# A change to a kernel

A Trainium2 kernel in raw Bass. Each change is traced through the code before it is run; then its result is given, and at the end why.

## The inputs

From the reference program:

~~~python
D_MODEL = 1024
BATCH = 1
SEQ = 256
DEPTH = 1
CHUNK = 64
RNN_WIDTH = 1024
RNN_BLOCKS = 16
RNN_BLOCK_DIM = RNN_WIDTH // RNN_BLOCKS
CONV_WIDTH = 4
LRU_C = 8.0
FOX_HEADS = 16
FOX_HEAD_DIM = 64
FOX_WIDTH = FOX_HEADS * FOX_HEAD_DIM
QUERY_BLOCK = 128
N_BRANCHES = 2
IN_COLS = 2 * RNN_WIDTH + 3 * FOX_WIDTH + FOX_HEADS + N_BRANCHES * D_MODEL
N_EXPERTS = 32
TOP_K = 4
D_FF = 1024
SWIGLU_LIMIT = 7.0
SWIGLU_ALPHA = 1.702
RMS_EPS = 1e-6
kernel_name = "hybrid_rglru_fox_moe_block"
_drawn_inputs = setup_inputs
def setup_inputs(seed: int = 0) -> dict:
    key = jax.random.key(seed)
    ks = jax.random.split(key, 24)
    f32 = jnp.float32
    nrm = lambda k, shape, scale: jax.random.normal(k, shape, f32) * scale
    u = jax.random.uniform(ks[9], (RNN_WIDTH,), f32, 0.9, 0.999)
    sig_l = u ** (1.0 / LRU_C)
    lru_lambda = jnp.log(sig_l) - jnp.log1p(-sig_l)
    return {
        "x": nrm(ks[0], (BATCH, SEQ, D_MODEL), 1.0),
        "g_mix": 1.0 + nrm(ks[1], (D_MODEL,), 0.02),
        "w_in": nrm(ks[2], (D_MODEL, IN_COLS), D_MODEL ** -0.5),
        "conv_w": nrm(ks[3], (CONV_WIDTH, RNN_WIDTH), CONV_WIDTH ** -0.5),
        "conv_b": nrm(ks[4], (RNN_WIDTH,), 0.01),
        "w_rg": nrm(ks[5], (RNN_BLOCKS, RNN_BLOCK_DIM, RNN_BLOCK_DIM), RNN_BLOCK_DIM ** -0.5),
        "b_rg": nrm(ks[6], (RNN_WIDTH,), 0.01),
        "w_ig": nrm(ks[7], (RNN_BLOCKS, RNN_BLOCK_DIM, RNN_BLOCK_DIM), RNN_BLOCK_DIM ** -0.5),
        "b_ig": nrm(ks[8], (RNN_WIDTH,), 0.01),
        "lru_lambda": lru_lambda,
        "b_f": 2.0 + nrm(ks[10], (FOX_HEADS,), 0.1),
        "w_lru_out": nrm(ks[11], (RNN_WIDTH, D_MODEL), RNN_WIDTH ** -0.5),
        "w_fox_out": nrm(ks[12], (FOX_WIDTH, D_MODEL), FOX_WIDTH ** -0.5),
        "w_o": nrm(ks[13], (D_MODEL, D_MODEL), D_MODEL ** -0.5),
        "g_ffn": 1.0 + nrm(ks[14], (D_MODEL,), 0.02),
        "w_router": nrm(ks[15], (D_MODEL, N_EXPERTS), D_MODEL ** -0.5),
        "b_router": nrm(ks[16], (N_EXPERTS,), 0.01),
        "w_gate_up": nrm(ks[17], (N_EXPERTS, D_MODEL, 2 * D_FF), D_MODEL ** -0.5),
        "b_gate_up": nrm(ks[18], (N_EXPERTS, 2 * D_FF), 0.01),
        "w_down": nrm(ks[19], (N_EXPERTS, D_FF, D_MODEL), D_FF ** -0.5),
        "b_down": nrm(ks[20], (N_EXPERTS, D_MODEL), 0.01),
        "g_final": 1.0 + nrm(ks[21], (D_MODEL,), 0.02),
    }
def setup_inputs(seed=0):
    import zlib
    import numpy as np
    out = dict(_drawn_inputs(seed))
    spreads = {}
    factors = {'b_rg': 26.616, 'b_ig': 25.74, 'b_gate_up': 8.0, 'b_down': 8.0, 'g_final': 20.972}
    for name, (base, spread) in spreads.items():
        noise = np.random.default_rng([zlib.crc32(name.encode()), seed]).standard_normal(out[name].shape)
        drawn = base * np.exp(spread * noise) if base else spread * noise
        out[name] = __import__('jax').numpy.asarray(drawn.astype(out[name].dtype))
    for name, factor in factors.items():
        out[name] = (out[name] * factor).astype(out[name].dtype)
    return out
~~~

## The kernel

This version passes the check below. Parts that the changes do not touch are left out, as marked.

~~~python
import math
from contextlib import ExitStack
import numpy as np
import concourse.bass as bass
from concourse import mybir
F32 = mybir.dt.float32
F32R = mybir.dt.float32r
I32 = mybir.dt.int32
ALU = mybir.AluOpType
ACT = mybir.ActivationFunctionType
AX = mybir.AxisListType
P = 128
S, D = 256, 1024
TT = S // P
KT = D // P
HEADS, HD = 16, 64
N_EXP, TOP_K, FF = 32, 4, 1024
CONV = 4
RMS_EPS = 1e-6
LRU_C = 8.0
LIMIT, ALPHA = 7.0, 1.702
MASKED = -1e30
BIG = 3.0e38
CC = 256
CHUNK = 2048
MIX_RING = 5
SLOTS = 64
ROUNDS = S // SLOTS
PAIRS = N_EXP // 2
GU_CHUNKS, DN_CHUNKS = KT, KT // 2
EXP_CHUNKS = GU_CHUNKS + DN_CHUNKS
ALL_CHUNKS = N_EXP * EXP_CHUNKS
C_LRU, C_K, C_Q, C_V, C_LG, C_GL, C_GF, C_WL, C_WF, C_WO = (4 * i for i in range(10))
MIX_CHUNKS = 40
W_IN_COL = {C_LRU: 0, C_K: 3072, C_Q: 2048, C_V: 4096, C_LG: 1024, C_GL: 5136, C_GF: 6160}
F_COL = 5120
assert MIX_CHUNKS % MIX_RING == 0
def together(e0):
    return [(e, c) for lo, hi in ((0, GU_CHUNKS), (GU_CHUNKS, EXP_CHUNKS)) for e in (e0, e0 + 1) for c in range(lo, hi)]
ORDER = together(0) + [(e, c) for e in range(2, N_EXP - 2) for c in range(EXP_CHUNKS)] + together(N_EXP - 2)
PLACE = {ec: q for q, ec in enumerate(ORDER)}
SCRATCH = 1024
N_PLACES = 24
PAIR_AT = [0, 2, 4, 6, 8, 10, 20, 22, 12, 14, 16, 18]
# ... lines 45 to 52 stand in the diff
    for turn, h in enumerate(range(N_PLACES + SINGLES, QUAD_FROM, 2)):
        loads.append((h, 2, PAIR_AT[(turn + SINGLES // 2) % len(PAIR_AT)]))
    for turn, h in enumerate(range(QUAD_FROM, ALL_CHUNKS, 4)):
        p = QUAD_AT[turn % len(QUAD_AT)]
        if h < QUAD_TO:
            loads.append((h, 4, p))
        elif h < ALL_CHUNKS - 2 * DN_CHUNKS:
            loads += [(h, 2, p), (h + 2, 2, p + 2)]
# ... lines 61 to 81 stand in the diff
                 w_lru_out, w_fox_out, w_o, g_ffn, w_router, b_router, w_gate_up, b_gate_up,
                 w_down, b_down, g_final, out):
    ctx = ExitStack()
    with ctx:
        def sb(name, shape, dt=F32):
            return ctx.enter_context(nc.sbuf_tensor(name, shape, dt))
        def bank(name):
            return ctx.enter_context(nc.psum_tensor(name, [P, 512], F32))
        def sem(name):
            return ctx.enter_context(nc.semaphore(name))
        def alias(name, shape, dt, at):
            return nc.alloc_sbuf_tensor_at(name, shape, dt, offset=at)
        BUF = 4 * CHUNK
        PADDED = 4 * KT * (S + CONV - 1)
        slab_bytes = 26 * BUF + PADDED
        sb("slab", [P, slab_bytes // 4])
        where = [nc.sbuf_base - slab_bytes]
        def take(n=BUF):
            at = where[0]
            where[0] += n
            return at
        def room(name, n):
            sb(name, [P, n // 4])
            return nc.sbuf_base - n
        in_order = ["spare", "spare2", "spare3", "spare4", "spare5", "spare6", "spare7", "lg", "k", "v", "q", "att", "xc", "mix2",
                    "mix3", "whi0", "r", "i", "whi1", "mix4", "mix0", "hl", "mix1", "lp"]
        place_at = [take(PADDED if n == "lp" else BUF) for n in in_order]
        at = dict(zip(in_order, place_at))
        mix_at = [at[f"mix{i}"] for i in range(MIX_RING)]
        mix = [alias(f"mix{i}", [P, CHUNK], F32, at) for i, at in enumerate(mix_at)]
        whi_at = [at[f"whi{i}"] for i in range(2)]
        w_hi = [alias(f"w_hi{i}", [P, KT, CC], F32R, at) for i, at in enumerate(whi_at)]
        w_lo = [alias(f"w_lo{i}", [P, KT, CC], F32R, at) for i, at in enumerate(mix_at)]
        k_at, lg_at, q_at, v_at, hl_at, xc_at, lp_at = (at[n] for n in ("k", "lg", "q", "v", "hl", "xc", "lp"))
        hh_at, x_at = take(), take()
        x_sb = alias("x_sb", [P, TT, D], F32, x_at)
        hT_hi = alias("hT_hi", [P, KT, S], F32R, hh_at)
# ... lines 119 to 123 left out
        I = alias("I", [P, KT, S], F32, i_at)
# ... lines 125 to 137 left out
        bias = [alias(f"bias{i}", [P, 3 * P], F32, b) for i, b in enumerate((bias_at, probs_at + 2 * 4 * 2 * 3 * P))]
# ... lines 139 to 170 left out
        assert [place_at[p] for p in FIRST] == [at[n] for n in (
# ... lines 172 to 174 left out
        slot = [alias(f"slot{i}", [P, CHUNK], F32, p) for i, p in enumerate(place_at)]
        pairs = {i: alias(f"pair{i}", [P, 2 * CHUNK], F32, place_at[i]) for i in sorted({p for _, n, p in LOADS if n == 2})}
        quads = {i: alias(f"quad{i}", [P, 4 * CHUNK], F32, place_at[i]) for i in QUAD_AT}
        spill = 8
        yo = slot[YO_PLACE].rearrange("p (t d) -> p t d", t=TT)
        h2T_mid, h2T_tail = (alias(n, [P, 2, S], F32, gl_at + 4 * 512 * i) for i, n in enumerate(("h2T_mid", "h2T_tail")))
# ... lines 181 to 186 left out
        gfin_b = slot[GFIN_PLACE][:, 0:D]
        junk = [slot[GFIN_PLACE][:, D:2 * D], yo[:, 1, :]]
# ... lines 189 to 202 left out
        route_at = room("route", sum(4 * TT * w for _, w in widths))
        lg, rep, top8, msk, expw = (alias(n, [P, TT, w], F32, route_at + 4 * TT * sum(x for _, x in widths[:i]))
                                    for i, (n, w) in enumerate(widths))
# ... lines 206 to 212 left out
        nothing = stat[:, 68:69]
        pj = [bank("pj0"), bank("pj1")]
        acc_pair = [ctx.enter_context(nc.psum_tensor(n, [P, 1024], F32)) for n in ("s", "pt")]
        ps, (pt, po) = ([both[:, 0:512], both[:, 512:1024]] for both in acc_pair)
        ga, gb = bank("ga"), bank("gb")
        ob = [po, ga]
        gate_banks = [ps, [ga, gb]]
        v_banks = [[pj[0], po], [pj[1], gb]]
        xT_bank = [ps[0], ps[1], pt, po]
        acc = [[ps[0], ps[1]], [pt, po]]
        out_banks = [[pt, po], pj]
        sig_first, sig = ps[0], pj[0]
        quarter_bank = [ga, gb, ps[0], ps[1]]
        pos_at = [bank[:, 256:256 + N_EXP] for bank in (ga, pj[1])]
        mix_loaded = [sem(f"mix{i}_loaded") for i in range(MIX_RING)]
        loaded = [sem(f"slot{i}_loaded") for i in range(N_PLACES)]
        x_loaded = [sem(f"x{t}_loaded") for t in range(TT)]
        rows_loaded, gatew_loaded, small_loaded, late_loaded = (
            sem(n) for n in ("rows_loaded", "gatew_loaded", "small_loaded", "late_loaded"))
# ... lines 232 to 255 left out
        sumsq2, sumsq2_ready, rms2, combT_psum, combT_ready, h2T_psum, h2T_ready, router_psum, neg_top, exp_top, mask_ready, pos_psum = (
            sem(n) for n in ("sumsq2", "sumsq2_ready", "rms2", "combT_psum", "combT_ready", "h2T_psum", "h2T_ready", "router_psum", "neg_top",
# ... lines 258 to 264 left out
        selw_transposed, selwt_ready, act_transposed, actT_ready, y_ready, scattered = (
            sem(n) for n in ("selw_transposed", "selwt_ready", "act_transposed", "actT_ready", "y_ready",
# ... lines 267 to 279 left out
                pair, half = divmod(c - g, 2)
                col = W_IN_COL[g] + pair * 2 * CC
                return w_in[half * D // 2:(half + 1) * D // 2, col:col + 2 * CC].rearrange("(k p) n -> p k n", p=P)
            if g == C_WO:
                half, pair = divmod(c - g, 2)
                return w_o[half * D // 2:(half + 1) * D // 2, pair * 2 * CC:(pair + 1) * 2 * CC].rearrange("(k p) n -> p k n", p=P)
            if g in W_IN_COL:
                w, col = w_in, W_IN_COL[g] + (c - g) * CC
            else:
                w, col = {C_WL: w_lru_out, C_WF: w_fox_out, C_WO: w_o}[g], (c - g) * CC
            return w[:, col:col + CC].rearrange("(k p) n -> p k n", p=P)
        @block.sync
        def _(sp):
            for t in range(TT):
                sp.dma_start(x_sb[:, t, :], x[0, t * P:(t + 1) * P, :]).then_inc(x_loaded[t], 16)
            def load_src(e, c, n):
                if c < GU_CHUNKS:
                    rows, i0 = w_gate_up[bass.ds(e, 1), c // 4 * 4 * P:(c // 4 + 1) * 4 * P, :], c % 4
                else:
                    j, i0 = divmod(c - GU_CHUNKS, 2)
                    rows = w_down[bass.ds(e, 1), 4 * j * P:4 * (j + 1) * P, :]
                return rows.rearrange("e (p i) n -> p (e i n)", i=4)[:, i0 * CHUNK:(i0 + n) * CHUNK]
            free_after = {mix_at[i]: (lambda c=MIX_CHUNKS - MIX_RING + i: sp.wait_ge(chunk_done, c + 1)) for i in range(MIX_RING)}
            for name in ("spare", "spare2", "spare3", "spare4", "spare5", "spare6", "spare7"):
                free_after[at[name]] = lambda: None
            free_after[lg_at] = lambda: sp.wait_ge(ylru_ready, 1)
            free_after[k_at] = lambda: sp.wait_ge(s_psum, HEADS)
            free_after[probs_at] = lambda: sp.wait_ge(o_psum, HEADS)
            free_after[v_at] = lambda: sp.wait_ge(o_psum, HEADS)
            free_after[q_at] = lambda: (sp.wait_ge(o_hi_ready, 2), sp.wait_ge(o_lo_ready, 2))
            free_after[hl_at] = lambda: sp.wait_ge(chunk_done, C_WF + 4)
            free_after[lp_at] = lambda: sp.wait_ge(merged_ready, 5)
            free_after[xc_at] = lambda: (sp.wait_ge(m_hi_ready, 5), sp.wait_ge(m_lo_ready, 5))
            free_after[whi_at[0]] = lambda: sp.wait_ge(chunk_done, MIX_CHUNKS - 1)
            def load_expert(load):
                h, n, p = LOADS[load]
                e, c = ORDER[h]
                if AFTER[load] < 0:
# ... lines 318 to 329 stand in the diff
                sp.dma_start(bias[head % 2][:, :], decay_rows[head:head + 1, :].broadcast_to([P, 3 * P])).then_inc(bias_loaded[head % 2], 16)
            for c in range(MIX_CHUNKS):
                if c == 4:
                    sp.wait_ge(preset, 2)
                    sp.dma_start(wf[:, :, 0:HEADS], w_in[:, F_COL:F_COL + HEADS].rearrange("(k p) n -> p k n", p=P)).then_inc(small_loaded, 16)
                    sp.dma_start(bf[:, :], b_f.rearrange("(h a) -> h a", a=1)).then_inc(small_loaded, 16)
                    sp.dma_start(wr[:, :, :].rearrange("p (m i) n -> p m (i n)", i=4),
                                 w_router.rearrange("(m p i) n -> p m (i n)", p=P, i=4)).then_inc(small_loaded, 16)
                    sp.dma_start(brt[:, :], b_router.rearrange("(a n) -> a n", a=1).broadcast_to([P, N_EXP])).then_inc(small_loaded, 16)
                if c in EARLY:
                    load_expert(EARLY[c])
                if c >= MIX_RING:
                    sp.wait_ge(chunk_done, c - MIX_RING + 1)
                if c == 0:
                    for part, landed in enumerate((first_front, mix_loaded[0])):
                        ks = slice(part * KT // 2, (part + 1) * KT // 2)
                        sp.dma_start(mix[0].rearrange("p (k n) -> p k n", k=KT)[:, ks, :], mixer_chunk_src(0)[:, ks, :]).then_inc(landed, 16)
                    continue
                sp.dma_start(mix[c % MIX_RING].rearrange("p (k n) -> p k n", k=KT // 2 if c // 4 * 4 in (C_V, C_WO) else KT),
                             mixer_chunk_src(c)).then_inc(mix_loaded[c % MIX_RING], 16)
                if c == C_V + 3:
                    sp.wait_ge(cum_ready, 1)
                    sp.dma_start(decay_rows[:, 0:P], fz[:, 3, 0:P]).then_inc(decay_stored, 16)
                    sp.dma_start(decay_rows[:, P:], fz[:, 3, :]).then_inc(decay_stored, 16)
                    sp.wait_ge(decay_stored, 32)
                    load_bias(0)
                    load_bias(1)
                elif C_V + 5 <= c < C_V + 3 + HEADS:
                    load_bias(c - (C_V + 3))
                if c == 7:
                    for w, first in ((w_rg, 0), (w_ig, 1)):
                        heads = w.rearrange("(j two) i o -> two i j o", two=2)
                        for h in range(2):
                            o0 = HD * ((first + h) % 2)
                            sp.dma_start(gate_w[HD * h:HD * h + HD, :, o0:o0 + HD], heads[h]).then_inc(gatew_loaded, 16)
            load_expert(len(EARLY))
            sp.wait_ge(logits_ready, HEADS)
            for q in range(4):
                sp.dma_start(bgu[q * N_EXP:(q + 1) * N_EXP, :], b_gate_up[:, q * 512:(q + 1) * 512]).then_inc(late_loaded, 16)
            def load_halves(load, part):
                h, _, p = LOADS[load]
                cols = slice(part * CHUNK // 2, (part + 1) * CHUNK // 2)
                sp.dma_start(pairs[p][:, :].rearrange("p (c x) -> p c x", c=2)[:, :, cols],
                             load_src(*ORDER[h], 2).rearrange("p (c x) -> p c x", c=2)[:, :, cols]).then_inc(loaded[p], 16)
            for load in range(len(EARLY) + 1, BY_HALVES[0]):
                if place_at[LOADS[load][2]] == at["mix2"]:
                    sp.wait_ge(chunk_done, C_WO + 2)
                    load_halves(BY_HALVES[0], 0)
                load_expert(load)
            sp.wait_ge(half_chunk, 3)
            load_halves(BY_HALVES[2], 0)
            sp.wait_ge(chunk_done, MIX_CHUNKS)
            load_halves(BY_HALVES[0], 1)
            load_halves(BY_HALVES[2], 1)
            for load in range(BY_HALVES[-1] + 1, len(LOADS) - 1):
                if load == BDN_LOAD:
                    sp.wait_ge(selw_ready, 1)
                    for g in range(4):
                        sp.dma_start(bdn[g * N_EXP:(g + 1) * N_EXP, :], b_down[:, g * CC:(g + 1) * CC]).then_inc(late_loaded, 16)
                load_expert(load)
            h, _, p = LOADS[-1]
            sp.wait_ge(chunk_done, MIX_CHUNKS + AFTER[-1] + 1)
            for part, landed in enumerate((loaded[p], end_loaded)):
                cols = slice(part * CHUNK // 2, (part + 1) * CHUNK // 2)
                sp.dma_start(slot[p][:, cols], load_src(*ORDER[h], 1)[:, cols]).then_inc(landed, 16)
# ... lines 395 to 398 left out
            with sp.If(over > 0):
                sp.wait_ge(chunk_done, MIX_CHUNKS + ALL_CHUNKS)
                with sp.Fori(1, ROUNDS) as r:
                    with sp.Fori(0, N_EXP) as e:
                        for c in range(EXP_CHUNKS):
                            sp.wait_ge(chunk_done, r * ALL_CHUNKS + e * EXP_CHUNKS + (MIX_CHUNKS + c - EXP_CHUNKS + 1))
                            sp.dma_start(slot[spill + c][:, :], load_src(e, c, 1)).then_inc(loaded[spill + c], 16)
            sp.end_ifs()
            for n, (t, h) in enumerate(((0, 0), (0, 1), (1, 0))):
# ... lines 408 to 412 left out
        def _(g):
# ... lines 414 to 442 left out
            g.tensor_tensor(w_lo[0][:, KT // 2:, :], mix[0][:, CHUNK // 2:].rearrange("p (k n) -> p k n", k=KT // 2),
# ... lines 444 to 457 left out
        def _(act):
# ... lines 459 to 524 left out
            for part, ready in enumerate((second_hi_front, hi_ready)):
# ... lines 526 to 540 left out
            for c in range(KT):
# ... lines 542 to 555 left out
                for j in (c, c + 1):
                    act.wait_ge(gates_psum, j + 1)
                    for gates, b_at, first in ((R, V_BRG, 0), (I, V_BIG, 1)):
                        for h in range(2):
                            o0, rows_h = HD * ((first + h) % 2), slice(HD * h, HD * h + HD)
# ... lines 561 to 564 left out
            for s in range(HEADS + 2):
# ... lines 566 to 574 left out
                if s < HEADS:
                    act.wait_ge(logits_ready, s + 1)
                    for q, (lo, hi) in enumerate(((0, P), (P, 3 * P))):
# ... lines 578 to 659 left out
            def sigmoid_of(n, to=sig):
                act.wait_ge(gate_ready, n + 1)
                act.activation(to[:, :], gate, ACT.Sigmoid, scale=ALPHA).then_inc(sig_ready, 1)
            def actT_copy(n, to=actT, src=pj[0]):
                act.wait_ge(act_transposed, n + 1)
                act.activation(to, src[:, :].rearrange("p (j h s) -> p j h s", h=2, s=SLOTS), ACT.Identity).then_inc(actT_ready, 1)
            def selWT_copy(p, src=pj[1]):
                act.wait_ge(selw_transposed, p + 1)
                act.activation(selWT, src[:, :].rearrange("p (i n) -> p i n", i=2), ACT.Identity).then_inc(selwt_ready, 1)
            def Y_copy(n, chunks=None):
                act.wait_ge(chunk_done, n * EXP_CHUNKS + (MIX_CHUNKS + EXP_CHUNKS) if chunks is None else chunks)
# ... lines 671 to 690 left out
            for n in range(2, N_EXP - 1):
# ... lines 692 to 702 left out
                if n == COMB_AT:
                    act.wait_ge(combT_psum, 1)
                    act.activation(combT, pj[1][:, 0:S], ACT.Identity).then_inc(combT_ready, 1)
# ... lines 706 to 713 left out
            with act.If(over > 0):
                with act.Fori(1, ROUNDS) as r:
                    with act.Fori(0, PAIRS) as p:
# ... lines 717 to 727 left out
            act.end_ifs()
# ... lines 729 to 747 left out
        def _(dve):
# ... lines 749 to 803 left out
            def taps(c, first, last):
                dve.wait_ge(tap_ready, 2 * c + 2)
                for i in range(first, last + 1):
# ... lines 807 to 875 left out
            for s in range(HEADS + 2):
                if 1 <= s <= HEADS:
# ... lines 878 to 880 left out
                    for q, (lo, hi) in enumerate(((0, P), (P, 3 * P))):
# ... lines 882 to 888 left out
                if s < HEADS:
                    dve.wait_ge(bias_masked, s + 1)
                    dve.wait_ge(s_psum, s + 1)
                    link(v.tensor_tensor(L[:, s % 2, :], ps[s % 2][:, 0:3 * P], bias[s % 2][:, :], ALU.add))
# ... lines 893 to 960 left out
            def build_onehot(p):
                v.tensor_copy(onehot[:, :, :].rearrange("p (i h) s -> p i h s", i=2),
                              half_pick[:, bass.ds(p * 2, 2), :].unsqueeze(3).broadcast_to([P, 2, 2, SLOTS])).then_inc(onehot_ready, 1)
# ... lines 964 to 967 left out
            def add_residual(pair, t):
                return v.tensor_tensor(strips(pair, t).rearrange("q i n -> q n i"),
                                       x_sb[:, t, pair * 512:(pair + 1) * 512].rearrange("q (n i) -> q n i", i=4),
                                       out_banks[pair][t][:, :].rearrange("q (n i) -> q n i", i=4), ALU.add)
            dve.wait_ge(chunk_done, C_WO + 3)
            for t in range(TT):
                add_residual(0, t).then_inc(dve_evac, 1)
            def add_last(t):
                add_residual(1, t).then_inc(x2_last, 1)
# ... lines 977 to 1039 left out
            def build_sel_at(p, marks):
                v.tensor_tensor(sel, iota[:, :, :].unsqueeze(1).broadcast_to([P, TT, 2, SLOTS]),
                                pos[:, :, bass.ds(p * 2, 2)].unsqueeze(3).broadcast_to([P, TT, 2, SLOTS]),
# ... lines 1043 to 1046 left out
            def weigh_sel_at(p, marks):
                wide = [P, 2, 2, SLOTS]
                halves = [selW[:, t, :, :].rearrange("p i (u s) -> p i u s", u=2) for t in range(TT)]
                for t in range(TT):
                    v.tensor_tensor(halves[t], iota[:, :, :].unsqueeze(1).broadcast_to(wide),
                                    pos[:, t, bass.ds(p * 2, 2)].unsqueeze(2).unsqueeze(3).broadcast_to(wide),
                                    ALU.is_equal).then_inc(marked, 1)
                dve.wait_ge(marked, marks + 3)
                for t in range(TT):
                    ins = v.tensor_tensor(halves[t], halves[t],
                                          comb[:, t, bass.ds(p * 2, 2)].unsqueeze(2).unsqueeze(3).broadcast_to(wide), ALU.mult)
# ... lines 1058 to 1063 left out
            def glu_of(n, chunks=None, sig=sig):
                dve.wait_ge(chunk_done, n * EXP_CHUNKS + (MIX_CHUNKS + GU_CHUNKS) if chunks is None else chunks)
# ... lines 1066 to 1095 left out
            for n in range(N_EXP):
# ... lines 1097 to 1101 left out
                if n % 2 and p < PAIRS:
# ... lines 1103 to 1107 left out
                    dve.wait_ge(chunk_done, n * EXP_CHUNKS + (MIX_CHUNKS + GU_CHUNKS + 1))
# ... lines 1109 to 1114 left out
            with dve.If(over > 0):
                with dve.Fori(1, ROUNDS) as r:
# ... lines 1117 to 1119 left out
                    with dve.Fori(0, PAIRS) as p:
# ... lines 1121 to 1123 left out
                        dve.wait_ge(chunk_done, n * EXP_CHUNKS + MIX_CHUNKS)
# ... lines 1125 to 1131 left out
            dve.end_ifs()
# ... lines 1133 to 1156 left out
        def _(pe):
            mm = nc.tensor.matmul
            pe.wait_ge(ident_ready, 1)
            def stay_awake(count, to=pj[1]):
                for _ in range(count):
                    mm(to[:, 0:P], ident[:, :], ident[:, :], start=True, stop=True)
            stay_awake(8)
            pe.wait_ge(norm_loaded, 16)
            nc.tensor.transpose(gb[:, 0:KT], rows[V_GMIX:V_GMIX + KT, :], ident[0:KT, 0:KT]).then_inc(vec_psum, 1)
            stay_awake(8)
# ... lines 1167 to 1186 left out
            def v_chunk(c):
# ... lines 1188 to 1196 left out
                for t in range(TT):
                    for m in range(KT // 2):
# ... lines 1199 to 1201 left out
                        for n, (w, x_) in enumerate(((w_hi[b], hT_hi), (w_hi[b], hT_lo), (w_lo[r], hT_hi))):
# ... lines 1203 to 1206 left out
            def chunk(c):
# ... lines 1208 to 1213 left out
                for a, k in [(a, k) for a in range(2) for k in range(KT)]:
                    if a == 0 and k == KT // 2:
                        pe.wait_ge(lo_back_ready, c)
                    for n, (w, x_) in enumerate(((w_hi[b], a_hi), (w_hi[b], a_lo), (w_lo[r], a_hi))):
                        to = gb[:, 0:S] if c == C_WF + 3 and a else pj[b][:, a * S:(a + 1) * S]
                        last = mm(to, w[:, k, a * P:(a + 1) * P], x_[:, k, :], start=(k == 0 and n == 0), stop=(k == KT - 1 and n == 2))
# ... lines 1220 to 1222 left out
            def out_slice(c, t, m):
                half, pair = divmod(c - C_WO, 2)
                k, b, r = half * KT // 2 + m, c % 2, c % MIX_RING
                for n, (w, x_) in enumerate(((w_hi[b], y_hi), (w_hi[b], y_lo), (w_lo[r], y_hi))):
# ... lines 1227 to 1247 left out
            def first_chunk():
                front, rear = range(0, KT // 2), range(KT // 2, KT)
                def product(w, x_, k, first=False, end=False):
                    for a in range(2):
                        last = mm((pj[0], gb)[a][:, 0:S], w[0][:, k, a * P:(a + 1) * P], x_[:, k, :], start=first, stop=end)
# ... lines 1253 to 1256 left out
                for k in front:
                    if k % 2 == 0:
                        if k:
                            stay_awake(1, pj[1])
                        pe.wait_ge(hT_hi_ready, k // 2 + 1)
                    product(w_hi, hT_hi, k, first=(k == 0))
# ... lines 1263 to 1314 left out
            for s in range(HEADS + 2):
                if s < HEADS and s % 2 == 0:
# ... lines 1317 to 1323 left out
                    for q, (c0, n) in enumerate(((0, P), (P, 2 * P))):
                        for h in range(2):
                            r0 = HD * h
                            last = mm(ps[h][:, c0:c0 + n], Q[r0:r0 + HD, j, q * P:(q + 1) * P], K[r0:r0 + HD, j, 0:n],
# ... lines 1328 to 1369 left out
                        last = nc.tensor.transpose(acc[c // 2][c % 2][:, j * S + t * P:j * S + (t + 1) * P],
                                                   x2[:, t, (2 * c + j) * P:(2 * c + j + 1) * P], ident[:, :])
                last.then_inc(h2T_psum, 1)
            def route(c, t):
                for k in (2 * c, 2 * c + 1):
                    last = mm((ga, gb)[t][:, 0:N_EXP], h2T_at(k)[:, t * P:(t + 1) * P], wr[:, k, :], start=(k == 0),
                              stop=(k == KT - 1))
                return last
            def last_chunk():
                pe.wait_ge(hi_ready, MIX_CHUNKS - 1)
                pe.wait_ge(lo_front_ready, MIX_CHUNKS)
                for t in range(TT):
                    for m in range(KT // 2):
                        if t == 0 and m == KT // 4:
                            pe.wait_ge(lo_back_ready, MIX_CHUNKS - 1)
                        if t == 1 and m == 0:
                            x2_transpose(0)
                            x2_transpose(1)
                        if t == 1 and m == 1:
                            x2_transpose(2, (0,))
                            x2_transpose(3, (0,))
                        if t == 1 and m == KT // 2 - 1:
                            pe.wait_ge(h2T_ready, 2)
                            route(0, 0)
                            route(1, 0)
                            pe.wait_ge(h2T_ready, 3)
                            route(2, 0)
                            pe.wait_ge(h2T_last, 1)
                            route(3, 0).then_inc(router_psum, 1)
                        last = out_slice(MIX_CHUNKS - 1, t, m)
                        if m == (KT // 2 - 1, KT // 4 - 1)[t]:
                            last.then_inc(half_chunk, 1)
                last.then_inc(chunk_done, 1)
            for c in range(3):
                out_chunk(C_WO + c)
            pe.wait_ge(wr_ready, 1)
            pe.wait_ge(ri_ready, 4 * KT)
# ... lines 1407 to 1412 stand in the diff
            pe.wait_ge(mask_ready, 1)
            mm(pos_at[0], tri, msk[:, 0, :], start=True, stop=True).then_inc(pos_psum, 1)
            mm(pos_at[1], ones, msk[:, 0, :], start=True, stop=False)
            pe.wait_ge(h2T_ready, 4)
            route(2, 1)
            pe.wait_ge(h2T_last, 2)
            route(3, 1).then_inc(router_psum, 1)
            def transpose_max():
                pe.wait_ge(maxp_ready, 1)
                nc.tensor.transpose(po[0:1, 0:P], stat[:, 36:37], ident[:, :]).then_inc(maxT_psum, 1)
            def add_residual(t, h):
                mm(acc[t][h][:, :], ident[:, :], as_read(x2)[:, t, h, :, :].rearrange("q i n -> q n i"), start=False, stop=True,
                   skip_group_check=True)
            def gather_half(b):
                for k in range(b * KT // 2, (b + 1) * KT // 2):
                    for t in range(TT):
                        last = mm((ga, gb)[b][:, k % 4 * P:(k % 4 + 1) * P], x2[:, t, k * P:(k + 1) * P], sel[:, t, :, :],
                                  start=(t == 0), stop=(t == TT - 1))
                last.then_inc(gathered, 1)
            def gate_up_bias(i, start=True):
                for b in range(2):
                    half = slice(b * 2 * N_EXP, (b + 1) * 2 * N_EXP)
                    mm(pj[b][:, :], onehot[half, 2 * i:2 * i + 2, :].rearrange("p h s -> p (h s)"), bgu[half, :], start=start,
                       stop=False, skip_group_check=not start)
            def gate_up(i, chunk_at, first=False, rear=None, between=None):
                if not first:
                    gate_up_bias(i)
                for c in range(GU_CHUNKS):
                    w = chunk_at(c)
                    if between:
                        between(c)
                    if first and c == 3:
                        gather_tile(2, 1)
                        gather_tile(3, 1)
                    if first and c % 4 < 2:
                        pe.wait_ge(first_by_act, c // 2 + c % 2 + 1)
                    elif first and c % 2 == 0:
                        pe.wait_ge(first_by_dve, c // 4 + 1)
                    if first and c == 2:
                        pe.wait_ge(late_loaded, 64)
# ... lines 1453 to 1456 left out
                    for q in range(4):
                        h = SLOTS * (q % 2)
                        last = mm(pj[q // 2][h:h + SLOTS, :], hg[:, c, i, :], w[:, q * 512:(q + 1) * 512],
                                  start=(first and c == 0), stop=(c == GU_CHUNKS - 1), skip_group_check=first)
                    last.then_inc(chunk_done, 1)
            def transpose_selW(to=pj[1]):
                for i in range(2):
                    for t in range(TT):
                        last = nc.tensor.transpose(to[:, (i * TT + t) * P:(i * TT + t + 1) * P], selW[:, t, i, :], ident[:, :])
                last.then_inc(selw_transposed, 1)
            def transpose_act(to=pj[0]):
                for j in range(4):
                    last = nc.tensor.transpose(to[:, j * P:(j + 1) * P],
                                               up.rearrange("p (r i) -> p i r", i=4)[:, j, :], ident[:, :])
                last.then_inc(act_transposed, 1)
            def transpose_comb():
                for t in range(TT):
                    for g in range(4):
                        last = mm(pj[1][g * N_EXP:(g + 1) * N_EXP, t * P:(t + 1) * P], comb[:, t, :], ident[:, :], start=True, stop=True)
                last.then_inc(combT_psum, 1)
            def add_down_bias():
                for step in range(2):
                    for t, g in ((0, step), (0, step + 2), (1, 1 - step), (1, 3 - step)):
                        rows_g = slice(g * N_EXP, (g + 1) * N_EXP)
                        mm(acc[t][g // 2][:, g % 2 * CC:(g % 2 + 1) * CC], combT[rows_g, t * P:(t + 1) * P], bdn[rows_g, :],
                           start=False, stop=True, skip_group_check=True).then_inc(combT_psum, 1)
                    pe.wait_ge(combT_psum, 5 + 4 * step)
            def down(i, chunk_at, actT=actT, to=gb, which=range(DN_CHUNKS), second_half=None):
                for c in which:
                    w = chunk_at(GU_CHUNKS + c)
                    for a in range(2):
                        f = 2 * c + a
                        if second_half and f == KT - 1:
                            second_half()
                        for q in range(2):
                            h = SLOTS * q
                            last = mm(to[h:h + SLOTS, :], actT[:, f % 4, f // 4, :],
                                      w[:, a * D + q * 512:a * D + (q + 1) * 512], start=(f == 0), stop=(f == KT - 1))
                    last.then_inc(chunk_done, 1)
            def scatter(i, t, first=False, Y=Y, signal=None):
                for q in range(2):
                    h = SLOTS * q
                    last = mm(acc[t][q][:, :], selWT[h:h + SLOTS, i, t * P:(t + 1) * P], Y[h:h + SLOTS, :],
                              start=first, stop=True, skip_group_check=True)
# ... lines 1501 to 1519 left out
            def chunk_of(n, c):
                h = PLACE[n, c]
                load = LOAD_OF[h]
                if h == LOADS[load][0] and load not in BY_HALVES[1::2]:
                    pe.wait_ge(loaded[PLACE_OF[h]], 16 * COUNT[load])
                first, n_halves, p = LOADS[load]
                if load in BY_HALVES:
                    side = (load - BY_HALVES[0]) % 2
                    return pairs[p - side][:, bass.ts(side, CHUNK)]
                return {1: slot, 2: pairs, 4: quads}[n_halves][p][:, bass.ts(h - first, CHUNK)]
# ... lines 1530 to 1537 left out
            gate_up(0, lambda c: chunk_of(0, c), first=True)
# ... lines 1539 to 1542 left out
            pe.wait_ge(up_ready, 1)
            gate_up(1, lambda c: chunk_of(1, c), between=early_transposes)
            pe.wait_ge(actT_ready, 1)
            down(0, lambda c: chunk_of(0, c), actT_first)
            pe.wait_ge(act_ready, 2)
            transpose_act()
            pe.wait_ge(y_ready, 1)
            gather_half(1)
            pe.wait_ge(selwt_ready, 1)
            for t in range(TT):
                scatter(0, t, True)
            pe.wait_ge(actT_ready, 2)
            pe.wait_ge(hgb_ready, 1)
            down(1, lambda c: chunk_of(1, c))
            def up_to_act(p, i, n, chunk_at, last=False):
                if i == 0:
                    pe.wait_ge(hga_ready, p)
                    pe.wait_ge(onehot_ready, p + 1)
                else:
                    pe.wait_ge(selwt_ready, p + 1)
                gate_up(i, chunk_at, rear=p if i == 0 else None)
                if not last:
                    if i == 0:
                        pe.wait_ge(sel_ready, p + 2)
                    else:
                        pe.wait_ge(y_ready, n)
                    gather_half(i)
                if i == 0:
                    pe.wait_ge(selw_ready, p + 1)
                    pe.wait_ge(up_ready, n + 1)
                    transpose_selW(ga if last else pj[1])
                pe.wait_ge(y_ready, n)
                scatter(1 - i, 0)
                pe.wait_ge(act_ready, n + 1)
                transpose_act(gb if last else pj[0])
                scatter(1 - i, 1)
            def before_down(p, i, n):
                pe.wait_ge(actT_ready, n + 1)
# ... lines 1581 to 1620 stand in the diff
            pe.wait_ge(selwt_ready, PAIRS)
            down(0, lambda c: chunk_of(N_EXP - 2, c), actT_late, which=range(0, 2))
            pe.wait_ge(act_ready, N_EXP)
            transpose_act()
            down(0, lambda c: chunk_of(N_EXP - 2, c), actT_late, which=range(2, 4))
            pe.wait_ge(actT_ready, N_EXP)
            down(1, lambda c: chunk_of(N_EXP - 1, c), to=ga, which=range(0, 1))
            pe.wait_ge(y_ready, N_EXP - 1)
            scatter(0, 0)
            down(1, lambda c: chunk_of(N_EXP - 1, c), to=ga, which=range(1, DN_CHUNKS), second_half=lambda: pe.wait_ge(end_loaded, 16))
            scatter(0, 1)
            over = pe.value_load(flag_i[0:1, 0:1], min_val=0, max_val=1)
            pe.wait_ge(y_ready, N_EXP)
            for t in range(TT):
                scatter(1, t, Y=Y_last, signal=bank_done)
            with pe.If(over > 0):
                with pe.Fori(1, ROUNDS) as r:
                    with pe.Fori(0, PAIRS) as p:
                        pair = r * PAIRS + p
                        pe.wait_ge(sel_ready, pair + 1)
                        gather_half(0)
                        gather_half(1)
                        pe.wait_ge(hga_ready, pair)
                        pe.wait_ge(hgb_ready, pair)
                        pe.wait_ge(onehot_ready, pair + 1)
                        for i in range(2):
                            n = r * N_EXP + p * 2 + i
                            def chunk_at(c):
                                pe.wait_ge(loaded[spill + c], n * 16 + 16 * (TOTAL[spill + c] - N_EXP + 1))
                                return slot[spill + c][:, :]
                            gate_up(i, chunk_at)
                            pe.wait_ge(act_ready, n + 1)
                            if i == 0:
                                pe.wait_ge(selw_ready, pair + 1)
                                transpose_selW()
                            transpose_act()
                            pe.wait_ge(actT_ready, n + 1)
                            pe.wait_ge(selwt_ready, pair + 1)
                            down(i, chunk_at)
# ... lines 1660 to 1662 left out
            pe.end_ifs()
_INS = ["x", "g_mix", "w_in", "conv_w", "conv_b", "w_rg", "b_rg", "w_ig", "b_ig", "lru_lambda", "b_f", "w_lru_out",
        "w_fox_out", "w_o", "g_ffn", "w_router", "b_router", "w_gate_up", "b_gate_up", "w_down", "b_down", "g_final"]
def kernel(**inputs):
# ... lines 1667 to 1670 left out
    for name in _INS:
        a = np.ascontiguousarray(inputs[name])
        arrays[f"in_{name}"] = a
        args.append(nc.dram_tensor(f"in_{name}", a.shape, mybir.dt.from_np(a.dtype), kind="ExternalInput").ap())
# ... lines 1675 to 1678 left out
~~~

## The check

Each version is built for the chip and then run in the instruction-level simulator with its race detector on. The run must end, and the outputs must be finite and agree with the reference within bounds. A version can fail by a data race, a semaphore race, a deadlock, NaN or inf, wrong values, a read of memory that it has not written, or a refusal by the build. The simulator fills memory that was never written with NaN and refuses most reads of bytes that still belong to an earlier tile.

## Change 1, to the kernel above

~~~diff
--- before.py
+++ after.py
@@ -45,8 +45,7 @@
 SINGLES = 12
 QUAD_AT = [0, 4, 8, 20, 12, 16]
 FIRST = [p + i for p in PAIR_AT for i in range(2)]
-COMB_AT = 8
-RESIDUAL_AT = 6
+COMB_AT = 14
 QUAD_FROM, QUAD_TO = EXP_CHUNKS * 8, EXP_CHUNKS * (N_EXP - 4)
 def plan():
     loads = [(h, 1, FIRST[h % N_PLACES]) for h in range(N_PLACES + SINGLES)]
@@ -61,21 +60,26 @@
         else:
             loads += [(h + m, 1, p + m) for m in range(4)]
     return loads
-LOOPED = range(QUAD_FROM // (2 * EXP_CHUNKS) + 1, QUAD_TO // (2 * EXP_CHUNKS))
+LOOPED = range(1, 14)
+IN_TURNS = range(2 * EXP_CHUNKS * LOOPED[0], 2 * EXP_CHUNKS * (LOOPED[-1] + 1))
 LOADS = plan()
 BY_HALVES = range(N_PLACES - 4, N_PLACES)
-AFTER, COUNT, LOAD_OF, PLACE_OF, TOTAL = [], [], {}, {}, [0] * N_PLACES
+AFTER, COUNT, SIGNAL, LOAD_OF, PLACE_OF, TOTAL = [], [], [], {}, {}, [0] * N_PLACES
 _last = {}
 for _i, (_h, _n, _p) in enumerate(LOADS):
     AFTER.append(max((_last.get(_p + _m, -1) for _m in range(_n))))
-    TOTAL[_p] += 1 if _i not in BY_HALVES else 2 * (_i in BY_HALVES[::2])
-    COUNT.append(TOTAL[_p])
+    if _h in IN_TURNS:
+        SIGNAL.append((QUAD_AT[(_h - IN_TURNS[0]) // 4 % len(QUAD_AT)], _n))
+    else:
+        SIGNAL.append((_p, 1 if _i not in BY_HALVES else 2 * (_i in BY_HALVES[::2])))
+    TOTAL[SIGNAL[-1][0]] += SIGNAL[-1][1]
+    COUNT.append(TOTAL[SIGNAL[-1][0]])
     for _m in range(_n):
         _last[_p + _m] = _h + _m
         LOAD_OF[_h + _m], PLACE_OF[_h + _m] = _i, _p + _m
 EARLY = {12: 0, 14: 1, 16: 2, 18: 3, 20: 4, 22: 5, 24: 6, 29: 7, 33: 8, 36: 9, 37: 10, 38: 11}
 GFIN_PLACE, YO_PLACE = 0, 4
-BDN_LOAD = next(i for i, (h, _, _) in enumerate(LOADS) if h >= 6 * EXP_CHUNKS)
+BDN_LOAD = next(i for i, (h, _, _) in enumerate(LOADS) if h >= 11 * EXP_CHUNKS)
 NVEC = 72
 V_GMIX, V_CONVW, V_CONVB, V_BRG, V_BIG, V_LAM, V_GFFN = 0, 8, 40, 48, 56, 64, 72
 def hybrid_block(nc, x, g_mix, w_in, conv_w, conv_b, w_rg, b_rg, w_ig, b_ig, lru_lambda, b_f,
@@ -318,12 +322,16 @@
                     free_after[place_at[p]]()
                 else:
                     sp.wait_ge(chunk_done, MIX_CHUNKS + AFTER[load] + 1)
-                to = {1: slot, 2: pairs, 4: quads}[n][p]
+                s, units = SIGNAL[load]
+                if h in IN_TURNS:
+                    to = quads[p - h % 4][:, h % 4 * CHUNK:(h % 4 + n) * CHUNK]
+                else:
+                    to = {1: slot, 2: pairs, 4: quads}[n][p][:, :]
                 if n < 4 or c < GU_CHUNKS:
-                    sp.dma_start(to[:, :], load_src(e, c, n)).then_inc(loaded[p], 16)
+                    sp.dma_start(to, load_src(e, c, n)).then_inc(loaded[s], 16 * units)
                 else:
-                    sp.dma_start(to[:, :].rearrange("p (m x) -> p m x", m=2),
-                                 w_down[bass.ds(e, 1), :, :].rearrange("e (m p i) n -> p (e m) (i n)", m=2, p=P)).then_inc(loaded[p], 16)
+                    sp.dma_start(to.rearrange("p (m x) -> p m x", m=2),
+                                 w_down[bass.ds(e, 1), :, :].rearrange("e (m p i) n -> p (e m) (i n)", m=2, p=P)).then_inc(loaded[s], 16 * units)
             def load_bias(head):
                 if head >= 2:
                     sp.wait_ge(logits_ready, head - 1)
@@ -1407,6 +1415,7 @@
             last_chunk()
             route(0, 1)
             route(1, 1)
+            stay_awake(2, ps[0])
             x2_transpose(2, (1,))
             x2_transpose(3, (1,))
             pe.wait_ge(prefix_ready, 2)
@@ -1581,40 +1590,41 @@
                 if i == 1:
                     pe.wait_ge(hgb_ready, p + 1)
             def chunk_in_turn(p, i, c):
-                h = 2 * EXP_CHUNKS * LOOPED[0] + i * EXP_CHUNKS + c
-                load = LOAD_OF[h]
-                for turn, at_p in enumerate(LOOPED):
-                    there = LOAD_OF[h + 2 * EXP_CHUNKS * turn]
-                    assert LOADS[there][1:] == LOADS[load][1:] and COUNT[there] == COUNT[load] + turn
-                    assert PLACE[2 * at_p + i, c] == h + 2 * EXP_CHUNKS * turn
-                first, n_halves, place = LOADS[load]
-                if h == first:
-                    pe.wait_ge(loaded[place], p * 16 + 16 * (COUNT[load] - LOOPED[0]))
-                return {2: pairs, 4: quads}[n_halves][place][:, bass.ts(h - first, CHUNK)]
-            for n in [*range(2, 2 * LOOPED[0]), *range(2 * LOOPED[-1] + 2, N_EXP - 2)]:
+                h = IN_TURNS[0] + i * EXP_CHUNKS + c
+                place = QUAD_AT[h // 4 % len(QUAD_AT)]
+                last = h // 4 * 4 + 3
+                units = COUNT[LOAD_OF[last]]
+                for at_p in LOOPED:
+                    turn = 2 * EXP_CHUNKS * (at_p - LOOPED[0])
+                    assert PLACE[2 * at_p + i, c] == h + turn and PLACE_OF[h + turn] == place + h % 4
+                    assert SIGNAL[LOAD_OF[last + turn]][0] == place and COUNT[LOAD_OF[last + turn]] == units + 4 * (at_p - LOOPED[0])
+                if h % 4 == 0:
+                    pe.wait_ge(loaded[place], p * 64 + 16 * (units - 4 * LOOPED[0]))
+                return quads[place][:, bass.ts(h % 4, CHUNK)]
+            with pe.Fori(LOOPED[0], LOOPED[-1] + 1) as turn:
+                for one in range(2):
+                    def chunk_at(c):
+                        return chunk_in_turn(turn, one, c)
+                    up_to_act(turn, one, turn * 2 + one, chunk_at)
+                    before_down(turn, one, turn * 2 + one)
+                    if one == 0:
+                        with pe.If(turn == COMB_AT // 2):
+                            transpose_comb()
+                            pe.wait_ge(late_loaded, 128)
+                            pe.wait_ge(combT_ready, 1)
+                            add_down_bias()
+                            for t in range(TT):
+                                for h in range(2):
+                                    add_residual(t, h)
+                        pe.end_ifs()
+                    down(one, chunk_at)
+            for n in range(2 * LOOPED[-1] + 2, N_EXP - 2):
                 p, i = divmod(n, 2)
-                if n == 2 * LOOPED[-1] + 2:
-                    with pe.Fori(LOOPED[0], LOOPED[-1] + 1) as turn:
-                        for one in range(2):
-                            def chunk_at(c):
-                                return chunk_in_turn(turn, one, c)
-                            up_to_act(turn, one, turn * 2 + one, chunk_at)
-                            before_down(turn, one, turn * 2 + one)
-                            down(one, chunk_at)
                 def chunk_at(c):
                     return chunk_of(n, c)
                 up_to_act(p, i, n, chunk_at)
                 before_down(p, i, n)
-                if n == COMB_AT:
-                    pe.wait_ge(selwt_ready, p + 1)
-                    transpose_comb()
                 down(i, chunk_at)
-                if n == COMB_AT:
-                    pe.wait_ge(late_loaded, 128)
-                    pe.wait_ge(combT_ready, 1)
-                    add_down_bias()
-                if RESIDUAL_AT <= n < RESIDUAL_AT + 2 * TT:
-                    add_residual((n - RESIDUAL_AT) // 2, n % 2)
             up_to_act(PAIRS - 1, 0, N_EXP - 2, lambda c: chunk_of(N_EXP - 2, c), last=True)
             gate_up(1, lambda c: chunk_of(N_EXP - 1, c))
             pe.wait_ge(actT_ready, N_EXP - 1)
~~~

### Trace

**Step 1. The hunks.**
- Constants: `COMB_AT` goes from 8 to 14 and `RESIDUAL_AT` is removed.
- Plan tables: `LOOPED` becomes 1..13 and `IN_TURNS` is 24..335. A new `SIGNAL` table names the semaphore and units of each load, and `COUNT` and `TOTAL` follow it. `BDN_LOAD` moves from h >= 72 to h >= 132.
- `load_expert`: the destination becomes a slice of `quads`, incremented by `16 * units` on `loaded[s]`.
- PE: `stay_awake(2, ps[0])` is added before `x2_transpose(2, (1,))`.
- PE expert loop: experts 2..27 run in a `Fori`, with one wait per four chunks. The comb transpose, down bias and four residual adds move into an `If` at turn 7, before `down(0)`. The wait `pe.wait_ge(selwt_ready, p + 1)` is gone.

**Step 2. Do places agree between loader and reader?** `EXP_CHUNKS` is 12, so singles cover h = 0..35, pairs 36..95 and quads 96..335.
- Single h = 25 has place 1, and `quads[1 - 1]` at column 1*2048 is slot 1.
- Pair h = 38 has turn 1 and `PAIR_AT[7]` = 22, so `quads[20]` at 2*2048.
- Pair h = 48 has turn 6 and place 0.
- Quad h = 96 has place 0, and (96-24)//4 = 18 gives `QUAD_AT[0]`.
- The reader uses `QUAD_AT[h // 4 % 6]`, and h = 24 gives 6 % 6 = 0.

One turn is 24 chunks, or six quads, so places repeat each turn. Every base lies in `QUAD_AT`, and a quad destination is the full 4*2048 columns, as before.

**Step 3. Semaphore totals.** Place 0 gets one unit from h = 0, then four from h = 24..27, so `units` = 5. At p = 1 the wait is 64 + 16*(5-4) = 80 = 16*5. At p = 7 it is 464 = 16*29, which is 1 + 4*7 units. At p = 13 it is 848 = 16*53. Place 16 starts with two units from load 20 (`BY_HALVES`), so its first wait is 96. The odd halves contribute zero, and `load_halves` posts 16 twice on `loaded[16]` and on `loaded[18]`. After the loop, h = 336 waits 16*54 on `loaded[0]`, and h = 338 waits 32 on `loaded[2]`, whose only earlier unit is from h = 2. The overflow formula at n = 32 is 16*(TOTAL + 1).

**Step 4. Can another DMA's partial increments meet a wait?** Load h = 48 posts to `loaded[0]` after chunk 25 is done, while chunks 26 and 27 may still run. PE waited for all of 24..27 at h = 24, so no wait on that total remains. Load h = 25 waits for chunk 1, which follows the wait for h = 0. Pair h = 46 posts on `loaded[16]` only after chunk 23, behind the wait for load 20. The Trainium skill's DMA page says a completion increment above 16 has its excess added by the sequencer. An early excess does no harm, because the full sum still needs every DMA to land.

**Step 5. Does waiting for four chunks at once deadlock?** Loads 24..27 need only chunks 0..3 done. Pairs 40..47 need chunks 17..23 at the latest. A later quad needs the chunk 24 or fewer places earlier. All of these precede the PE wait in PE order. `BDN_LOAD` is h = 132; the loads before it need at most chunk 107, while PE wants `late_loaded` >= 128 after chunk 175. The four `bgu` loads give 64 and the four `bdn` loads 64, so 128 is reached.

**Step 6. `stay_awake(2, ps[0])`.** `x2_transpose(0)` put transposes in `acc[0][0]`, which is `ps[0]`. Is its reader finished? `last_chunk` has `pe.wait_ge(h2T_ready, 2)` before `route(0, 0)` and `route(1, 0)`, which consume the copied parts for c = 0 and 1. The next transposes write `acc[1][0]` = `pt`. Later PE uses of `ps[0]` through `quarter_bank` or `scatter(0, t, True)` follow in PE order. The matmul form with `ident` matches existing calls. No conflict is visible.

**Step 7. Bias and residual accumulation.** `transpose_comb` gives `combT_psum` 1; the two steps bring it to 5 and 9, matching `5 + 4 * step`. `add_down_bias` and `add_residual` use start=False into `acc`, which `scatter(0, t, True)` began. Moving them changes only the order of summation. Different row tiles in one bank stay separated by the two `combT_psum` waits, and the earlier `scatter` is separated by the wait on `combT_ready`. The lines placing `combT` and `bdn` in memory are left out.

**Step 8. Who still reads `pj[1]` when `transpose_comb` writes it?** At n = 14, p = 7, PE runs in `up_to_act`: `transpose_selW` into `pj[1]`, `scatter(1, 0)`, a wait on `act_ready`, `transpose_act` into `pj[0]`, `scatter(1, 1)`. `before_down` then waits only on `actT_ready` >= 15, since its `hgb_ready` wait is for i = 1. `transpose_comb()` next writes `pj[1][..., 0:S]`. The reader to be ordered is `selWT_copy(7)` on ACT, which reads all of `pj[1]` and posts `selwt_ready` 8. The removed line waited for exactly that.

**Step 9. Does `actT_ready` stand in for it?** It would if ACT ran `selWT_copy(7)` before `actT_copy(14)`. The ACT body, lines 692 to 702, is left out. Printed lines bear on the order, though.
- `scatter(1, 0)` and `scatter(1, 1)` of n = 14 still read the previous pair's `selWT[:, 1]`, while `selWT_copy` rewrites both halves. It must therefore come after `scatter(1, 1)`, which PE issues after `transpose_act`. `actT_copy` needs only `transpose_act`.
- PE waits for `actT_ready` first and `selwt_ready` later in the overflow loop. For i = 1, `selwt_ready` >= p + 1 is waited on only before the next `gate_up`, the next writer of `pj[1]`.

This fits `actT_copy` first, with `selWT_copy` overlapping `down(0)`. Under that order nothing printed keeps the comb matmuls behind the ACT read. The PSUM page of the Trainium skill says a TensorE write against a ScalarE read of one bank and quadrant is a collision, which the hardware does not arbitrate.

**Step 10. Does a later wait help?** `combT_ready` comes after the write, so it protects only what follows. In the old order `selWT_copy` precedes the `combT` copy on ACT, because PE waited for it before transposing; the cycle is thus not closed by this pair. Whether ACT needs `down(14)` before its `combT` copy rests on unprinted lines, so no deadlock is claimed.

**Step 11. Weighing.** The load plan, totals and `ps[0]` writes hold. The fault likely to be met first is the unordered write of `pj[1]` at turn 7 against the `selWT` copy, a data race and bank conflict. The remaining doubt is ACT's hidden order: if it copies `selWT` before `actT`, the existing wait would cover the access and the version would likely pass.

Verdict before the run: it fails with a data race (chance of passing: 35 in 100).

### Result

The version failed with a data race.

~~~text
PsumBankConflict: PSUM bank conflict (core 0): Activation READ(pj1) and the earlier PE WRITE(pj1) both use PSUM bank 1, partitions 0-31, and nothing orders them: the earlier instruction is PE instruction #2965 and engine Activation is only synchronized with PE instructions through #2960.
Prior Instruction I-5546 :  PE Matmult out=[dt.float32@pj1_set+128:[[512, 32], [1, 128]]] in=[dt.float32@ident_set:[[128, 128], [1, 128]], dt.float32@GL_74_set+1952:[[2048, 128], [1, 32]]] start_tensor_calc=True stop_tensor_calc=True tile_size=(128, 32) tile_position=(0, 0) 
Current Instruction I-1399 : ACT Activation wait:S[selw_transposed]>=8 out=[dt.float32@GL_74_set+1024:[[2048, 128], [1, 512]]] in=[dt.float32@pj1_set:[[512, 128], [1, 512]], 0, 1, 0] func=ActivationFunctionType.Identity  update:S[selwt_ready]++1
~~~

## Trying a fix

Steps 8 and 9 found it: the prior PE Matmult at `pj1_set+128` belongs to `transpose_comb` (t = 1, g = 0), and the Activation waiting for `selw_transposed` >= 8 is `selWT_copy(7)`. The repair restores the dropped `selwt_ready` wait, at 8, before that first write.

~~~diff
--- before.py
+++ after.py
@@ -1610,4 +1610,5 @@
                     if one == 0:
                         with pe.If(turn == COMB_AT // 2):
+                            pe.wait_ge(selwt_ready, turn + 1)
                             transpose_comb()
                             pe.wait_ge(late_loaded, 128)
~~~

At turn 7 the wait asks for 8, which `selWT_copy(7)` posts after reading `pj1`, so all eight comb matmuls follow that read. Its input is already transposed, so the wait itself should end. The remaining risk is the `combT_ready` wait, now before `down(0)`: a left-out ACT line that needs that down first would deadlock. A hidden race over `bdn` or `combT` is also possible, but passing is more likely. Chance of passing: 79 in 100.

The patched version passed the check.

The run confirms that the added wait orders the comb matmuls behind `selWT_copy(7)`, and that the early `combT_ready` wait does not deadlock; the patched version was not run on a chip. The patch cures the fault. It gives up only the overlap of `transpose_comb` with that copy at turn 7, which was the fault itself. The loop, the load plan and `stay_awake(2, ps[0])` stay; no run tested them apart.

## Why change 1 failed

The rule, from the message and the PSUM page, is that two engines' accesses to one PSUM bank and 32-partition quadrant must be ordered; here the ACT read of `pj[1]` had to be done before PE wrote it again. In the passing kernel `pe.wait_ge(selwt_ready, p + 1)`, directly before `transpose_comb()`, kept it.

On a chip (not run), the PSUM page has such an overlap raise `PSUM_COLLISION` with wrong data. An earlier overwrite would also spoil the i = 0 half of `selWT`.

The trace in hindsight. The forecast before the first run was right. Steps 8 and 9 decided it and hold. Step 8 named the removed wait, `pj[1]`, turn 7 and the count 8. Step 9 inferred, without the left-out ACT lines, that ACT copies `actT` before `selWT`; the result agrees in that nothing ordered the `selWT` copy before the comb writes. Step 10's open doubt, whether the early `combT_ready` wait could deadlock, is settled for the simulator by the patched version, which keeps that wait and passed.

To carry over. When a block that writes a shared PSUM bank moves and loses a wait, check that the remaining waits cover the last reader of that bank itself; here `actT_ready` did not stand in for `selwt_ready`, although ACT raises both.
